# A change to a kernel

A Trainium2 kernel in raw Bass. Each change is traced through the code before it is run; then its result is given, and at the end why.

## The inputs

From the reference program:

~~~python
D_MODEL = 1024
BATCH = 1
SEQ = 1024
DEPTH = 2
DEC_BATCH = 8
DEC_SEQ = 4
PAST_LEN = 2048
PAGE_SIZE = 128
N_EVEN = (DEPTH + 1) // 2
N_ODD = DEPTH // 2
CONV_CH = D_MODEL // 2
CONV_W = 3
DA_HEADS = 4
DA_DIM = D_MODEL // (4 * DA_HEADS)
DA_WIDTH = 2 * DA_HEADS * DA_DIM
IN0 = 3 * CONV_CH + 3 * DA_WIDTH
ML_HEADS = 4
ML_DIM = D_MODEL // ML_HEADS
ML_CHUNK = 64
IN1 = 4 * D_MODEL + 2 * ML_HEADS
D_FF = -(-8 * D_MODEL // (3 * 256)) * 256
Q_BLOCK = 128
EPS = 1e-6
kernel_name = "hybrid_conv_diffattn_mlstm_decode_step"
_drawn_inputs = setup_inputs
def setup_inputs(seed: int = 0) -> dict:
    key = jax.random.key(seed)
    ks = jax.random.split(key, 24)
    n_pages = PAST_LEN // PAGE_SIZE
    n_used = DEC_BATCH * n_pages
    n_phys = n_used + n_used // 4
    def nrm(k, shape, scale):
        return jax.random.normal(k, shape, jnp.float32) * scale
    return {
        'x_prompt': nrm(ks[0], (BATCH, SEQ, D_MODEL), 1.0),
        'x_sample': nrm(ks[1], (DEC_BATCH, DEC_SEQ, D_MODEL), 1.0),
        'cache_k': nrm(ks[2], (N_EVEN, n_phys, PAGE_SIZE, DA_HEADS, 2 * DA_DIM), 1.0),
        'cache_v': nrm(ks[3], (N_EVEN, n_phys, PAGE_SIZE, DA_HEADS, 2 * DA_DIM), 1.0),
        'state_conv': nrm(ks[4], (N_EVEN, DEC_BATCH, CONV_W - 1, CONV_CH), 1.0),
        'state_C': nrm(ks[5], (N_ODD, DEC_BATCH, ML_HEADS, ML_DIM, ML_DIM), ML_DIM ** -0.5),
        'state_n': nrm(ks[6], (N_ODD, DEC_BATCH, ML_HEADS, ML_DIM), 1.0),
        'state_m': nrm(ks[7], (N_ODD, DEC_BATCH, ML_HEADS), 1.0),
        'page_table': jax.random.permutation(ks[8], n_phys)[:n_used].reshape(DEC_BATCH, n_pages).astype(jnp.int32),
        'norms': 1.0 + nrm(ks[9], (DEPTH, 4, D_MODEL), 0.05),
        'w_in0': nrm(ks[10], (N_EVEN, D_MODEL, IN0), D_MODEL ** -0.5),
        'conv_w0': nrm(ks[11], (N_EVEN, CONV_W, CONV_CH), CONV_W ** -0.5),
        'lam0': nrm(ks[12], (N_EVEN, 4, DA_DIM), 0.1),
        'subln_g0': 1.0 + nrm(ks[13], (N_EVEN, 2 * DA_DIM), 0.05),
        'w_out0': nrm(ks[14], (N_EVEN, D_MODEL, D_MODEL), D_MODEL ** -0.5),
        'w_in1': nrm(ks[15], (N_ODD, D_MODEL, IN1), D_MODEL ** -0.5),
        'b_if1': jnp.concatenate([nrm(ks[16], (N_ODD, ML_HEADS), 0.1),
                                  3.0 + nrm(ks[17], (N_ODD, ML_HEADS), 0.1)], axis=-1),
        'mh_g1': 1.0 + nrm(ks[18], (N_ODD, D_MODEL), 0.05),
        'w_out1': nrm(ks[19], (N_ODD, D_MODEL, D_MODEL), D_MODEL ** -0.5),
        'w_gu': nrm(ks[20], (DEPTH, D_MODEL, 2 * D_FF), D_MODEL ** -0.5),
        'w_down': nrm(ks[21], (DEPTH, D_FF, D_MODEL), D_FF ** -0.5),
    }
def setup_inputs(seed=0):
    import zlib
    import numpy as np
    out = dict(_drawn_inputs(seed))
    spreads = {}
    factors = {}
    for name, (base, spread) in spreads.items():
        noise = np.random.default_rng([zlib.crc32(name.encode()), seed]).standard_normal(out[name].shape)
        drawn = base * np.exp(spread * noise) if base else spread * noise
        out[name] = jnp.asarray(drawn.astype(out[name].dtype))
    for name, factor in factors.items():
        out[name] = (out[name] * factor).astype(out[name].dtype)
    return out
~~~

## The kernel

This version passes the check below. Parts that the changes do not touch are left out, as marked.

~~~python
import math
from collections import namedtuple
from contextlib import ExitStack
import concourse.bass as bass
from concourse import mybir
F32 = mybir.dt.float32
F16 = mybir.dt.float16
BF16 = mybir.dt.bfloat16
I32 = mybir.dt.int32
ALU = mybir.AluOpType
ACT = mybir.ActivationFunctionType
AX = mybir.AxisListType
ds = bass.ds
P = 128
D = 1024
KD = D // P
SEQ = 1024
NB, NS = 8, 4
TS = NB * NS
# ... lines 20 to 22 left out
CH = D // 2
HEADS = 4
HC = CH // P
PAGE = 128
NPG = 16
# ... lines 28 to 35 left out
RING = 16
# ... lines 37 to 40 left out
class Chain:
# ... lines 42 to 46 left out
    def mark(self, ins):
        self.n += 1
        ins.then_inc(self.sem, 1)
# ... lines 50 to 55 left out
def build(nc, x_p, x_s, cache_k, cache_v, state_conv, state_C, state_n, state_m, page_table, norms, w_in0,
# ... lines 57 to 59 left out
    with ctx:
# ... lines 61 to 69 left out
        ident = sb("ident", [P, P])
# ... lines 71 to 83 left out
        ps = ctx.enter_context(nc.psum_tensor("ps", [P, 8, 512], F32))
# ... lines 85 to 159 left out
        SIX = (0, 1, 2, 3, 4, 5)
        def add_load(src, k, n, raw):
            which, spans = {0: (0, "a"), 1: (1, "b"), "rows": (1, "d"), "both": (0, "ab")}[raw]
# ... lines 163 to 182 left out
        def add_visit(src, kt, role, n=P, k0=0, home=None):
# ... lines 184 to 208 left out
        def add_panel(v, by, ring=SIX):
            return [add_unit(v, by, g, ring=ring) for g in range(3)]
        def load_tile(sp, l):
            src, k, n, raw, which, turn, after, first = LOADS[l]
# ... lines 213 to 239 left out
        def split_hi(act, v):
            kt, n = VISITS[v][1:3]
# ... lines 242 to 254 left out
        def split_lo(dve, v):
            kt, n = VISITS[v][1:3]
# ... lines 257 to 277 left out
        def unit_part(pe, n, x, ks):
            v, col, g, bank, prev = UNITS[n][0:5]
            kt, w, m, k0 = VISITS[v].kt, VISITS[v].n, P, VISITS[v].k0
# ... lines 281 to 501 left out
        for i in range(HEADS):
            for first, by in ((3 * CH, "act"), (4 * CH, "dve"), (5 * CH, "act")):
                add_panel(add_visit(w_cols(w_in0[0], slice(first + i * P, first + i * P + P)), KD, ("in0",)), by,
                          ring=(6, 7) if i or first == 5 * CH else SIX if first == 3 * CH else (6, 7, 1))
        for i in range(HC):
            for first, by in ((CH, "act"), (2 * CH, "dve"), (0, "dve")):
                add_panel(add_visit(w_cols(w_in0[0], slice(first + i * P, first + i * P + P)), KD, ("in0",)), by,
                          ring=(7,) if i else (6, 7))
# ... lines 510 to 665 left out
        def act_chain(act, b, g):
            gg = 3 * b + g
            def root(a):
                act.wait_ge(rs_made[a], gg)
                if a and gg:
                    u_made(act, gg - 1, KD - 1)
                act.wait_ge(h_summed if a else y_summed, gg + 1)
                act.activation(rs_y[a], ps[:, 6 + a, 0:GW], ACT.Abs_reciprocal_sqrt, bias=eps_col[:, :]).then_inc(
                    rs_out[a], 1)
                act.wait_ge(rs_out[a], 2 * gg + 1)
                act.activation(rs_t[a], rs_y[a], ACT.Square).then_inc(rs_out[a], 1)
# ... lines 677 to 685 left out
            for k in range(0, KD, 2):
                h_made(act, gg, k)
                act.activation(ybuf[:, k:k + 2, cols(g)], hT[:, k:k + 2, cols(g)], ACT.Square).then_inc(hsq_ready, 1)
                yield
            act.wait_ge(h_part, PART_TURN[1, gg] + 1)
            act.activation(part_h, ps[:, 7, 0:GW], ACT.Copy, scale=1 / 32).then_inc(part_made, 1)
# ... lines 692 to 694 left out
            for j in range(4):
                act.wait_ge(t_ready, KD + 4 * gg + j + 1)
                act.activation(u[:, 0, 2 * j:2 * j + 2, cols(g)], ybuf[:, 2 * j:2 * j + 2, cols(g)],
                               ACT.Copy).then_inc(u_hi, 1)
                yield
        def dve_chain(dve, chain, b, g):
            gg = 3 * b + g
            def root(a):
                dve.wait_ge(rs_out[a], 2 * gg + 2)
                chain.link(dve.scalar_tensor_tensor(rs_t[a], ps[:, 6 + a, 0:GW], D * EPS, rs_t[a], ALU.add, ALU.mult))
                dve.scalar_tensor_tensor(rs[a], rs_t[a], -3.0, rs_y[a], ALU.add, ALU.mult).then_inc(rs_made[a], 1)
                dve.wait_ge(rs_made[a], gg + 1)
# ... lines 707 to 753 left out
        def act_last_units(act, b, g):
            for i, n in enumerate(PASS[b][g]):
                splits_hi(act, n)
                if UNITS[n].by == "act":
                    act.wait_ge(unit_done, n + 1)
                    act.activation(ybuf[:, i, cols(g)], ps[:, UNITS[n].bank, 0:GW], ACT.Copy, scale=1 / WS).then_inc(
# ... lines 760 to 783 left out
        def pe_passes(pe, b, x):
            for g in range(3):
                for i, n in enumerate(PASS[b][g]):
                    if b == 0 and g == 2 and i == 0:
                        pe.wait_ge(os_lo, 2)
# ... lines 789 to 937 left out
        def pe_ffn(pe, layer):
            for n in FFU[layer][12:]:
# ... lines 940 to 942 left out
                kind, _, half_, i = VISITS[UNITS[n].visit].role
# ... lines 944 to 950 left out
        def act_cast(act, layer, half_, i, m, turn):
            act.wait_ge(evac["dve"], turn)
            act.activation(hid[:, 0, i + m, :], arena[:, 21 + m, :], ACT.Copy).then_inc(hid_hi, 1)
        def act_product(act, n, pending):
            (kind, layer, half_, i, name, _, _), extra, mn = products[n]
            x, key = pair_psum(n), (layer, half_, i)
            if name in ("M1", "M6"):
                act.wait_ge(unit_done, n + 1)
                act.wait_ge(evac["dve"], extra["free"])
                act.activation(keep[name == "M6"], x, ACT.Copy).then_inc(evac["act"], 1)
            elif name == "M7":
# ... lines 962 to 967 left out
                act.activation((silu_of if kind == "gate" else up_of)(*mn), x, ACT.Copy).then_inc(evac["act"], 1)
# ... lines 969 to 1012 left out
        def act_t_job(act, n):
# ... lines 1014 to 1016 left out
            for a in range(2):
                act.wait_ge(evac["dve"], t_turn[n] + a)
                act.activation(t_of[:, 2 * a:2 * a + 2, 0, k, :], two(19 + a), ACT.Copy).then_inc(hid_hi, 1)
# ... lines 1020 to 1055 left out
        def act_ffn(act, units_):
            pending = []
            for n in units_:
# ... lines 1059 to 1068 left out
                if kind == "up":
                    drained(act, n)
                    act.activation(hid[:, 0, i, cols(g)], hidf[:, cols(g)], ACT.Copy).then_inc(hid_hi, 1)
# ... lines 1072 to 1079 left out
                if kind == "down":
                    act.activation(ybuf[:, i, cols(g)], ps[:, bank, 0:GW], ACT.Copy, scale=1 / WS).then_inc(
# ... lines 1082 to 1142 left out
        def act_outputs(act, g):
            for tt in OUT_TILES[g]:
                act.wait_ge(y_t, tt + 1)
                act.activation(out_rows(tt), flat(6, D), ACT.Copy).then_inc(y_ev, 1)
                yield
        def act_end(act):
# ... lines 1149 to 1161 left out
            for tt in (5, 7):
                act.wait_ge(y_t, tt + 1)
                act.activation(out_rows(tt), flat(2 * (tt - 5), D), ACT.Copy).then_inc(y_ev, 1)
# ... lines 1165 to 1182 left out
        ring = hT[:, :, :].rearrange("p a t -> p (a t)")[:, 0:RING * CH].rearrange("p (r c) -> p r c", r=RING)
# ... lines 1184 to 1188 left out
        v_own = arena[0:TS, 27, 0:CH].rearrange("p (h e) -> p h e", h=HEADS)
# ... lines 1190 to 1200 left out
        sm_max, sm_neg = small[:, 80:85], small[:, 85:86]
        sm_sum, sm_scale = small[:, 86:91], small[:, 91:92]
        o_ss, oz_x, oz_y, oz_z = (small[:, 92 + 4 * i:96 + 4 * i] for i in range(4))
        square_junk = small[:, 128:256]
        flat2 = lambda a: rows(a, 2).rearrange("p a t -> p (a t)")
        q_blk = arena[:, 19, 0:SEQ].rearrange("p (h b n) -> p h b n", h=HEADS, b=NB)
        probs = flat2(20)[:, 0:2 * SEQ + TS]
        wt = arena[:, 22, 0:SEQ].rearrange("p (k n) -> p k n", k=NPG)
        wt_own = arena[0:TS, 23, 0:64]
        comb = arena[:, 23, 64:128]
        kt = [arena[:, 24 + i, 0:SEQ].rearrange("p (h n) -> p h n", h=HEADS) for i in range(2)]
        o_sb = arena[:, 26, 0:CH].rearrange("p (b e) -> p b e", b=4)
        o_n = arena[:, 26, CH:2 * CH].rearrange("p (b e) -> p b e", b=4)
# ... lines 1214 to 1221 left out
        kv_stored = sem("kv_stored")
# ... lines 1223 to 1231 left out
        page_loaded = [sem(f"page_loaded{i}") for i in range(RING // 2)]
        page_used = sem("page_used")
        ids_loaded = sem("ids_loaded")
        kp_ev = [sem("kp_ev0"), sem("kp_ev1")]
        kp_used = sem("kp_used")
        own_t, max_ready, exps, comb_ready = sem("own_t"), sem("max_ready"), sem("exps"), sem("comb_ready")
        q_ready, o_zero = sem("q_ready"), sem("o_zero")
        wt_t, wt_dve, wt_act = sem("wt_t"), sem("wt_dve"), sem("wt_act")
        o_done, o_ev = sem("o_done"), sem("o_ev")
        oz_in, oz_out, os_ready, os_t = sem("oz_in"), sem("oz_out"), sem("os_ready"), sem("os_t")
        os_hi, os_lo = sem("os_hi"), sem("os_lo")
        x_moved = sem("x_moved")
        spilled, restored = sem("spilled"), sem("restored")
        def act_proj0(act, v0, v1_):
            later = None
            for n in range(VISITS[v0].units[0], VISITS[v1_].units[-1] + 1):
# ... lines 1248 to 1250 left out
                if later is not None:
# ... lines 1252 to 1254 left out
                    act.activation(mix[:, 0, UNITS[later].visit // 3 - HEADS, cols(UNITS[later].g)],
                                   y_b[:, cols(UNITS[later].g)], ACT.Copy).then_inc(yb_hi, 1)
# ... lines 1257 to 1262 left out
                if v >= CXB and m == 0:
                    act.wait_ge(unit_done, n + 1)
                    act.wait_ge(gate_c_used, h - HEADS)
                    act.activation(gate_c[:, cols(g)], ps[:, bank, 0:GW], ACT.Copy, scale=1 / WS).then_inc(
                        evac["act"], 1)
                yield
            if later is not None:
                drained(act, later)
                act.activation(mix[:, 0, UNITS[later].visit // 3 - HEADS, cols(UNITS[later].g)],
                               y_b[:, cols(UNITS[later].g)], ACT.Copy).then_inc(yb_hi, 1)
# ... lines 1273 to 1380 left out
        def pe_head(pe, h):
# ... lines 1382 to 1404 left out
            for j, src in enumerate((vT, kT)):
                ins = pe.transpose(ps[0:TS, 4, j * P:(j + 1) * P], src[:, h, SEQ:T], ident[:, :])
# ... lines 1407 to 1413 left out
            for i in range(8):
                for which in next_scores(h, i):
                    pe_scores(pe, *which)
                for p_ in range(2 if i >= 4 else 1):
# ... lines 1418 to 1427 left out
                    for j in range(4 * p_, min(i + 1, 4 * p_ + 4)):
                        ins = pe.transpose(ps[:, 4, (j % 4) * P:(j % 4 + 1) * P],
                                           prob[2 * (i % 2)][:, j * P:(j + 1) * P], ident[:, :])
# ... lines 1431 to 1446 left out
        def act_exp(act, h, i, c):
# ... lines 1448 to 1453 left out
            act.activation(prob[n % 4][:, 0:(i + 1) * P], score_cols(i, c)[:, 0:(i + 1) * P], ACT.Exp,
                           bias=neg_mx[:, n % 4:n % 4 + 1],
                           accum_out=lsum[:, h % 2, i, c:c + 1]).then_inc(p_ready, 1)
# ... lines 1457 to 1459 left out
        def act_tail(act, h, half_):
            act.wait_ge(at_t, 2 * h + half_ + 1)
            act.activation(mix[:, 0, HC + h, 512 * half_:512 * half_ + 512], ps[:, 5, :], ACT.Copy,
                           scale=gains[:, GS:GS + 1]).then_inc(at_hi, 1)
        def act_head(act, h):
# ... lines 1465 to 1469 left out
            act.wait_ge(kv_stored, 32 * h)
            for j in range(2):
                act.wait_ge(vk_t, 5 * h + j + 1)
                act.activation(v_nat[:, 512 * j:512 * j + 512], ps[:, 4 + j, :], ACT.Copy).then_inc(v_ev, 1)
# ... lines 1474 to 1478 left out
            act.activation(kv_s_nat[1][:, h, :], ps[0:TS, 4, 0:P], ACT.Copy).then_inc(v_ev, 1)
# ... lines 1480 to 1484 left out
            for i in range(8):
# ... lines 1486 to 1488 left out
                act.activation(prob_t[i % 2][:, 0:w], ps[:, 4, 0:w], ACT.Copy).then_inc(pt_ev["act"], 1)
# ... lines 1490 to 1497 left out
                act.activation(att[:, i * P:(i + 1) * P], ps[:, 5, 0:P], ACT.Copy)
                act.activation(square_junk, ps[:, 5, 0:P], ACT.Square,
                               accum_out=ssum[:, h % 2, i:i + 1]).then_inc(pv_ev, 1)
# ... lines 1501 to 1505 left out
        def dve_maxima(dve, h, i):
            for c in range(2):
                n = 2 * i + c
                dve.wait_ge(s_done, 16 * h + n + 1)
                dve.tensor_reduce(neg_mx[:, n % 4:n % 4 + 1], score_cols(i, c)[:, 0:(i + 1) * P], AX.X, ALU.max,
# ... lines 1511 to 1536 left out
        def dve_head(dve, chain, h):
# ... lines 1538 to 1545 left out
            dve.wait_ge(kv_stored, 32 * h)
# ... lines 1547 to 1563 left out
            for i in range(8):
                for which in next_scores(h, i):
                    dve_maxima(dve, *which)
# ... lines 1567 to 1574 left out
                    for hh, ii in next_scores(h, i):
                        dve_mixed(dve, chain, hh, ii)
                yield
        def dve_queries(dve, chain):
            chain.link(dve.memset(arena[:, 19, 0:SEQ], 0.0))
            for b in range(NB):
                for c in range(2):
                    n = 8 * (b % 4) + 4 * c
# ... lines 1583 to 1592 stand in the diff
                eng.wait_ge(page_used, f - RING + 1)
            eng.dma_start(ring[:, f % RING, :], cache[0, ds(page, 1), :, :, :].rearrange("a t h e -> (a t) (h e)")
                         ).then_inc(page_loaded[f % RING // 2], 16)
        def sp_samples(sp):
# ... lines 1597 to 1618 stand in the diff
                load_tile(sp, v + 4)
                for _ in range(6):
                    yield
        def pe_samples(pe):
            def page_ready(f):
                pe.wait_ge(page_loaded[f % RING // 2], 32 * (f // RING + 1))
            yield
            for half_ in range(2):
                pe_tail(pe, HEADS - 1, half_)
                yield
            pe.wait_ge(pt_ev["act"], 8 * HEADS)
            pe.wait_ge(pt_ev["dve"], 4 * HEADS)
# ... lines 1631 to 1662 stand in the diff
                    for b in range(4 * r_, 4 * r_ + 4):
                        ins = pe.matmul(ps[32 * h:32 * h + 32, 4, 0:TS], q_blk[:, h, b, :], kT[:, h, SEQ:T],
                                        start=False, stop=(b % 4 == 3), skip_group_check=True)
                ins.then_inc(own_t, 1)
                yield
                yield
                pe.wait_ge(comb_ready, r_ + 1)
                pe.matmul(ps[0:TS, 4, 0:64], probs[:, 2 * SEQ:2 * SEQ + TS], comb, start=True, stop=True).then_inc(wt_t, 1)
                for p in range(8):
                    ins = pe.matmul(ps[:, 5, 64 * p:64 * p + 64], probs[:, P * p:P * p + P], comb, start=True, stop=True)
                ins.then_inc(wt_t, 1)
                yield
                pe.wait_ge(wt_dve, 2 * r_ + 1)
                for p in range(8):
                    ins = pe.matmul(ps[:, 4, 64 * p:64 * p + 64], probs[:, P * (p + 8):P * (p + 9)], comb, start=True,
# ... lines 1678 to 1726 stand in the diff
                    act.activation(probs[:, 512 * j:512 * j + 512], ps[:, j, :], ACT.Exp, bias=sm_neg,
                                   accum_out=sm_sum[:, j:j + 1]).then_inc(exps, 1)
                act.activation(probs[:, 2 * SEQ:2 * SEQ + TS], ps[:, 4, 0:TS], ACT.Exp, bias=sm_neg,
                               accum_out=sm_sum[:, 4:5]).then_inc(exps, 1)
                yield
                act.wait_ge(wt_t, 3 * r_ + 2)
# ... lines 1733 to 1756 stand in the diff
            dve.wait_ge(v_ev, 3 * HEADS)
            dve.wait_ge(kv_stored, 32 * HEADS)
            chain.mark(dve.tensor_copy(v_own, kv_s_nat[1]))
            for v in (CXB + 1, CXB + 2):
                drained(dve, last_unit(v))
            dve.memset(ps[:, 6, :], 0.0).then_inc(o_zero, 1)
            dve.wait_ge(const_ready, 3)
            chain.mark(dve.tensor_reduce(part[:, 0:1], pick[:, 0, :], AX.X, ALU.add))
            chain.link(dve.tensor_reduce(part[:, 1:2], pick[:, 1, :], AX.X, ALU.add))
            chain.mark(dve.scalar_tensor_tensor(part[:, 2:3], part[:, 1:2], neg_lam, part[:, 0:1], ALU.mult, ALU.add))
            chain.link(dve.tensor_tensor(pick[:, 0, :], pick[:, 0, :], pick[:, 1, :], ALU.add))
            yield
# ... lines 1769 to 1788 stand in the diff
                yield
                dve.wait_ge(exps, 5 * r_ + 5)
                chain.link(dve.tensor_reduce(sm_scale, sm_sum, AX.X, ALU.add))
                chain.link(dve.reciprocal(sm_scale, sm_scale))
                chain.link(dve.tensor_tensor(sm_scale, sm_scale, part[:, 2:3], ALU.mult))
                dve.tensor_scalar(comb, pick[:, 0, :], sm_scale, None, ALU.mult).then_inc(comb_ready, 1)
                yield
                dve.wait_ge(wt_t, 3 * r_ + 1)
                dve.tensor_copy(wt_own, ps[0:TS, 4, 0:64]).then_inc(wt_dve, 1)
                yield
# ... lines 1799 to 1815 stand in the diff
                    ins = dve.scalar_tensor_tensor(
                        mix[:, 1, HC + h, t].rearrange("p (b t) -> p b t", b=4),
# ... lines 1818 to 1824 stand in the diff
        def wo_part(i, g):
            return u_row.rearrange("p a t -> p (a t)").rearrange("p (s g t) -> p s g t", s=2 * KD, g=3)[
                :, 2 * i:2 * i + 2, g, :]
        flat_rows = lambda a, n: rows(a, n).rearrange("p a t -> p (a t)")
        wk = flat_rows(16, 3)[:, 0:NTT * MLD].rearrange("p (c d) -> p c d", c=NTT)
        ML1 = MLD + 2
        vn = flat_rows(19, 3)[:, 0:NTT * ML1].rearrange("p (c e) -> p c e", c=NTT)
# ... lines 1832 to 1892 left out
        def pe_gate_columns(pe):
            pe.wait_ge(rows_ready, 1)
            drained(pe, holder_of_0)
            for k, src in enumerate((aa, we, e_row)):
                for c in range(NTT):
                    w = P if c < NTT - 1 else TS
                    ins = pe.transpose(ps[0:w, 0, (k * NTT + c) * HEADS:(k * NTT + c + 1) * HEADS],
                                       src[:, c * P:c * P + w], ident[0:HEADS, 0:HEADS])
            ins.then_inc(col_t, 1)
        def act_first_heads(act):
            act.wait_ge(gate_loaded, 32)
            for n in WAVE[1]:
# ... lines 1905 to 1913 left out
                elif role[2] < 2:
                    act.activation(q_of[0][:, role[2], cols(g)], ps[:, bank, 0:GW], ACT.Copy, scale=1 / WS).then_inc(
# ... lines 1916 to 1936 left out
        def dve_gate_zeros(dve, chain):
# ... lines 1938 to 1940 left out
            chain.mark(dve.memset(samples(reset)[:, :, 0:1], 0.0))
            chain.mark(dve.memset(m_prev[:, 0:1], 0.0))
            chain.mark(dve.memset(acol[:, :, :, :], 0.0))
            chain.mark(dve.memset(hT[:, 6, 0:2 * 288], 0.0))
        def dve_gates(dve, chain):
# ... lines 1946 to 1965 left out
            for t in range(NS):
# ... lines 1967 to 1970 left out
            chain.mark(dve.tensor_copy(m_last[:, 0:8], chunks(m_row)[:, :, P - 1]))
            chain.link(dve.tensor_copy(m_last[:, 8:16], samples(m_row)[:, :, NS - 1]))
            dve.tensor_tensor(chunks(we), chunks(aa), m_last[:, 0:8].rearrange("p (c a) -> p c a", a=1).to_broadcast(
                [HEADS, 8, P]), ALU.subtract)
            dve.tensor_tensor(samples(we), samples(aa), m_last[:, 8:16].rearrange("p (c a) -> p c a", a=1)
                              .to_broadcast([HEADS, NB, NS]), ALU.subtract)
# ... lines 1977 to 1979 left out
            dve.tensor_tensor(samples(i_row), m_prev[:, 8:16].rearrange("p (c a) -> p c a", a=1).to_broadcast(
                [HEADS, NB, NS]), samples(m_row), ALU.subtract)
# ... lines 1982 to 1985 left out
            dve.tensor_copy(m_out[:, 1:1 + NB], samples(mt)[:, :, NS - 1]).then_inc(r_dve, 1)
        def dve_gate_columns(dve, chain):
# ... lines 1988 to 1990 left out
            chain.mark(dve.tensor_copy(acol[0:TS, :, 8:9, :], ps[0:TS, 0, 0:3 * NTT * HEADS].rearrange(
                "p (k c h) -> p k c h", k=3, c=NTT)[:, :, 8:9, :]))
            chain.mark(dve.memset(vn[:, :, MLD:ML1], 1.0))
# ... lines 1994 to 1996 left out
        def act_qkvo(act, h):
            for n in qkvo_units(h):
# ... lines 1999 to 2005 left out
                if m not in (2, 3):
                    act.wait_ge(unit_done, n + 1)
                    act.activation((q_of[h % 2], k1, v1, o1)[m // 2][:, m % 2, cols(g)], ps[:, UNITS[n].bank, 0:GW],
                                   ACT.Sigmoid if m >= 6 else ACT.Copy, scale=1 / WS).then_inc(evac["act"], 1)
# ... lines 2010 to 2024 left out
        def pe_halves(pe, units_, x):
            for n in units_:
                kt = VISITS[UNITS[n].visit].kt
# ... lines 2028 to 2047 left out
        def act_chunk(act, chain, h):
            def tokens(t, out):
                n, bank = (t, 5) if out is vn else (5 + t, 5 - t % 2)
                act.wait_ge(vn_t, 10 * h + n + 1)
                if t < 4:
                    act.activation(out[:, 2 * t:2 * t + 2, 0:MLD],
                                   ps[:, bank, :].rearrange("p (a e) -> p a e", a=2), ACT.Copy).then_inc(vn_ev, 1)
                else:
                    act.activation(out[0:TS, 8, 0:MLD], ps[0:TS, bank, 0:MLD], ACT.Copy).then_inc(vn_ev, 1)
            def normaliser(b):
# ... lines 2058 to 2060 left out
                act.activation(cs[b % CSL][:, :, MLD:ML1], n_h[:, b, :].rearrange("p (k a) -> p k a", a=1).to_broadcast(
                    [P, 2, ML1 - MLD]), ACT.Copy).then_inc(nc_ready, 1)
            def statistics(c):
# ... lines 2064 to 2067 left out
                act.activation(junk[0:w, :], hc[0:w, c, :], ACT.Square, bias=neg_mean[0:w, c:c + 1],
                               accum_out=sqs[0:w, c:c + 1]).then_inc(stat_ready, 1)
# ... lines 2070 to 2111 left out
        def pe_chunk(pe, h):
# ... lines 2113 to 2221 left out
            for k in range(2):
                pe.transpose(ps[:, 2 + 3 * k, 0:TS], hc[0:TS, 8, k * P:(k + 1) * P],
                             ident[0:TS, 0:TS]).then_inc(hs_t, 1)
            yield
        def dve_chunk(dve, chain, h):
# ... lines 2227 to 2234 left out
            def outputs(c, bank):
                w = P if c < NTT - 1 else TS
                den, d_, r_ = ps[0:w, bank, MLD:MLD + 1], den_[0:w, :], rec_[c % 2][0:w, :]
                chain.link(dve.tensor_tensor(d_, den, a_h[0:w, 2, c:c + 1], ALU.max))
                chain.link(dve.scalar_tensor_tensor(d_, den, -1.0, d_, ALU.mult, ALU.max))
                chain.link(dve.reciprocal(r_, d_))
                dve.scalar_tensor_tensor(hc[0:w, c, :], ps[0:w, bank, 0:MLD], r_, hc[0:w, c, :], ALU.mult,
                                         ALU.mult).then_inc(hc_ready, 1)
# ... lines 2243 to 2250 left out
            def scaled(c, w):
                return dve.tensor_scalar(hc[0:w, c, :], hc[0:w, c, :], neg_mean[0:w, c:c + 1],
                                         roots[0:w, 2, c:c + 1], ALU.add, ALU.mult)
# ... lines 2254 to 2270 left out
            def batch_state(b):
# ... lines 2272 to 2278 left out
                ins.then_inc(n_made, 1) if b == NB - 1 else chain.mark(ins)
# ... lines 2280 to 2344 left out
            scaled(8, TS).then_inc(hs_ready, 1)
# ... lines 2346 to 2379 left out
        def _(sp):
            for tt in range(NTT):
                w = P if tt < NTT - 1 else TS
                src = x_p[0, tt * P:tt * P + w, :] if tt < NTT - 1 else x_s.rearrange("b t d -> (b t) d")
                if tt % 2 == 0:
                    sp.dma_start(arena[0:w, tt, 0:D], src).then_inc(x_loaded[tt], 16)
            sp.dma_start(gains_nat[0:64, :], norms.rearrange("l n (k p) -> (l n k) p", p=P)).then_inc(gain_loaded, 16)
            sp.dma_start(gains_nat[64:72, :], mh_g1.rearrange("a (k p) -> (a k) p", p=P)).then_inc(gain_loaded, 16)
            sp.dma_start(gains_nat[72:73, :], subln_g0).then_inc(gain_loaded, 16)
            sp.dma_start(gains_nat[73:85, :], conv_w0.rearrange("a w (k p) -> (a w k) p", p=P)).then_inc(gain_loaded, 16)
            sp.dma_start(sc_nat, state_conv.rearrange("a b t c -> (a b t) c")).then_inc(gain_loaded, 16)
            sp.dma_start(n_rows, state_n.rearrange("a b h (k p) -> (a b h k) p", p=P)).then_inc(gain_loaded, 16)
            for v in range(2):
                load_tile(sp, v)
            sp.dma_start(lam_rows, lam0.rearrange("a f d -> a (f d)").partition_broadcast(P)).then_inc(lam_loaded, 16)
            sp.dma_start(page_ids[:, :], page_table.rearrange("(a b) n -> a (b n)", a=1)).then_inc(ids_loaded, 16)
# ... lines 2396 to 2401 left out
            sp.wait_ge(ids_loaded, 16)
            sp.wait_ge(x_moved, 16)
            sp.wait_ge(t_ready, KD)
# ... lines 2405 to 2412 left out
            for tt in range(NTT):
                w = P if tt < NTT - 1 else TS
                if tt in (6, 8):
                    sp.wait_ge(x_ev, NTT + (1 if tt == 6 else 2))
                else:
                    sp.wait_ge(y_ev, 7 if tt == 7 else tt + 1)
                dst = y_p[0, tt * P:tt * P + w, :] if tt < NTT - 1 else y_s.rearrange("b t d -> (b t) d")
                sp.dma_start(dst, out_rows(tt)[0:w, :]).then_inc(out_done, 16)
            sp.wait_ge(out_done, 16 * NTT)
        @block.gpsimd
        def _(pool):
# ... lines 2424 to 2463 left out
            for h in range(HEADS):
                for ev, src, dst, n in ((v_ev, v_nat, v_p, 2), (k_ev, k_nat, k_p, 2)):
                    pool.wait_ge(ev, 3 * h + n)
                    pool.dma_start(dst[0, 0].rearrange("(c p) h e -> p c h e", p=P)[:, :, h:h + 1, :],
                                   src.rearrange("p (c a e) -> p c a e", c=8, a=1)).then_inc(kv_stored, 16)
# ... lines 2469 to 2475 left out
            pool.wait_ge(page_used, 2 * NB * NPG)
# ... lines 2477 to 2536 left out
            pool.wait_ge(kv_stored, 32 * HEADS)
# ... lines 2538 to 2541 left out
        def _(act):
# ... lines 2543 to 2546 left out
            for tt in range(NTT):
# ... lines 2548 to 2551 left out
                ins = act.activation(sq[tt % 2][0:w, 0:D], arena[0:w, tt, 0:D], ACT.Square,
                                     accum_out=roots[0:w, 3, tt:tt + 1])
# ... lines 2554 to 2575 left out
        def _(dve):
# ... lines 2577 to 2603 left out
            dve.tensor_reduce(lam_e, lam_prod.rearrange("p (f d) -> p f d", f=2), AX.X, ALU.add).then_inc(lam_ready, 1)
# ... lines 2605 to 2613 left out
            dve.wait_ge(kv_stored, 32 * HEADS)
# ... lines 2615 to 2625 left out
        def _(pe):
# ... lines 2627 to 2693 left out
~~~

## The check

Each version is built for the chip and then run in the instruction-level simulator with its race detector on. The run must end, and the outputs must be finite and agree with the reference within bounds. A version can fail by a data race, a semaphore race, a deadlock, NaN or inf, wrong values, a read of memory that it has not written, or a refusal by the build. The simulator fills memory that was never written with NaN and refuses most reads of bytes that still belong to an earlier tile.

## Change 1, to the kernel above

~~~diff
--- before.py
+++ after.py
@@ -1583,10 +1583,23 @@
                     ins = dve.tensor_copy(q_blk[64 * c:64 * c + 64, :, b, n:n + NS],
                                           qT[64 * c:64 * c + 64, :, SEQ + NS * b:SEQ + NS * b + NS])
             ins.then_inc(q_ready, 1)
-        ROUND_FILL = ((1, 0, 0, 0, 0, 0, 0, 0) * 4 + (2, 2, 2, 2) + (1, 0, 0) * 10 + (1, 0) + (1, 1, 1))
-        SAMPLE_FILL = (1, 1, 0) + ROUND_FILL * 2
+        SAMPLE_FILL = ((1, 1, 0) + (1, 0, 0, 0, 0) * 6 + (0, 0) + (2, 2, 2, 2) + (1, 0, 0, 0, 0) * 6 + (0, 0) +
+                       (2, 2, 2, 2) + (1, 1, 0) * 10 + (1, 0) + (1, 1, 1))
+        FINISH_AT = 8
+        def page_of(f):
+            if f < 64:
+                return 0, 0, f
+            if f >= 192:
+                return 1, 1, f - 192
+            q, e = (f - 64) // 4, (f - 64) % 4
+            return (0, 1, 2 * q + e) if e < 2 else (1, 0, 2 * q + e - 2)
+        def key_page(r_, q):
+            return 64 + 4 * q if r_ else 2 * q
+        def value_page(r_, q):
+            return 192 + 2 * q if r_ else 66 + 4 * q
         def load_page(eng, f):
-            cache, b, p = (cache_k, cache_v)[f // 64 % 2], 4 * (f // 128) + f // NPG % 4, f % NPG
+            which, r_, n = page_of(f)
+            cache, b, p = (cache_k, cache_v)[which], 4 * r_ + n // NPG, n % NPG
             page = eng.value_load(page_ids[0:1, b * NPG + p:b * NPG + p + 1], min_val=0,
                                  max_val=cache_k.shape[1] - 1)
             if f >= RING:
@@ -1597,22 +1610,13 @@
             f = RING
             for _ in range(3):
                 yield
-            for _ in range(2):
-                for _ in range(32):
-                    if f // 2 % 2 == 0 and f < 2 * NB * NPG:
-                        load_page(sp, f)
-                        load_page(sp, f + 1)
-                    f += 2
-                    yield
-                for _ in range(4):
-                    yield
-                for _ in range(32):
-                    if f // 2 % 2 == 0 and f < 2 * NB * NPG:
-                        load_page(sp, f)
-                        load_page(sp, f + 1)
-                    f += 2
-                    yield
-                for _ in range(3):
+            for n, pairs_ in ((32, 1), (4, 0), (32, 2), (4, 0), (32, 1), (3, 0)):
+                for _ in range(n):
+                    for _ in range(pairs_):
+                        if f // 2 % 2 == 0 and f < 2 * NB * NPG:
+                            load_page(sp, f)
+                            load_page(sp, f + 1)
+                        f += 2
                     yield
         def sp_proj0(sp, v0, v1_):
             for v in range(v0, v1_ + 1):
@@ -1631,32 +1635,32 @@
             pe.wait_ge(at_hi, 2 * HEADS)
             pe.wait_ge(at_lo, 2 * HEADS)
             pe.wait_ge(q_ready, 1)
-            for r_ in range(2):
-                def scores(q):
-                    n, b, j = 32 * r_ + q, 4 * r_ + q // 8, q % 8
-                    pe.wait_ge(kp_ev[0], n + 1)
-                    pe.wait_ge(kp_ev[1], n + 1)
-                    pe.wait_ge(exps, 5 * r_)
+            def scores(r_, q):
+                n, b, j = 32 * r_ + q, 4 * r_ + q // 8, q % 8
+                pe.wait_ge(kp_ev[0], n + 1)
+                pe.wait_ge(kp_ev[1], n + 1)
+                pe.wait_ge(exps, 5 * r_)
+                for h in range(HEADS):
+                    ins = pe.matmul(ps[32 * h:32 * h + 32, j // 2, 256 * (j % 2):256 * (j % 2) + 256],
+                                    q_blk[:, h, b, :], kt[n % 2][:, h, :], start=(b % 4 == 0 and j % 2 == 0),
+                                    stop=(b % 4 == 3), skip_group_check=True)
+                ins.then_inc(kp_used, 1)
+            def keys(r_, q):
+                if r_:
+                    pe.wait_ge(wt_act, 1)
+                    pe.wait_ge(wt_dve, 2)
+                for e in range(2):
+                    f = key_page(r_, q) + e
+                    page_ready(f)
+                    pe.wait_ge(kp_ev[e], 32 * r_ + q)
                     for h in range(HEADS):
-                        ins = pe.matmul(ps[32 * h:32 * h + 32, j // 2, 256 * (j % 2):256 * (j % 2) + 256],
-                                        q_blk[:, h, b, :], kt[n % 2][:, h, :], start=(b % 4 == 0 and j % 2 == 0),
-                                        stop=(b % 4 == 3), skip_group_check=True)
-                    ins.then_inc(kp_used, 1)
-                if r_:
-                    pe.wait_ge(os_lo, 1)
-                for q in range(32):
-                    for e in range(2):
-                        f = 128 * r_ + 2 * q + e
-                        page_ready(f)
-                        pe.wait_ge(kp_ev[e], 32 * r_ + q)
-                        for h in range(HEADS):
-                            ins = pe.transpose(ps[:, 4 + e, h * P:(h + 1) * P], ring[:, f % RING, h * P:(h + 1) * P],
-                                               ident[:, :])
-                        ins.then_inc(page_used, 1)
-                    if q:
-                        scores(q - 1)
-                    yield
-                scores(31)
+                        ins = pe.transpose(ps[:, 4 + e, h * P:(h + 1) * P], ring[:, f % RING, h * P:(h + 1) * P],
+                                           ident[:, :])
+                    ins.then_inc(page_used, 1)
+                if q:
+                    scores(r_, q - 1)
+            def middle(r_):
+                scores(r_, 31)
                 pe.matmul(ps[:, 4, 0:TS], smask[:, r_, :], ident[0:TS, 0:TS], start=True, stop=False,
                           skip_group_check=True)
                 for h in range(HEADS):
@@ -1678,49 +1682,76 @@
                                     stop=True)
                 ins.then_inc(wt_t, 1)
                 yield
+            def values(r_, q):
+                b = q // 8
                 pe.wait_ge(o_zero, 1)
                 pe.wait_ge(o_ev, r_)
-                for q in range(32):
-                    b = q // 8
-                    pe.wait_ge(wt_act, r_ + 1)
-                    pe.wait_ge(wt_dve, 2 * r_ + 2)
-                    for e in range(2):
-                        f, p = 128 * r_ + 64 + 2 * q + e, (2 * q + e) % NPG
-                        page_ready(f)
-                        for h in range(HEADS):
-                            n = 16 * h + NS * b
-                            ins = pe.matmul(ps[32 * h:32 * h + NS, 6, b * P:(b + 1) * P], wt[:, p, n:n + NS],
-                                            ring[:, f % RING, h * P:(h + 1) * P], start=(p == 0), stop=False,
-                                            skip_group_check=True)
-                        ins.then_inc(page_used, 1)
-                    if q % 8 == 7:
-                        for h in range(HEADS):
-                            n = 16 * h + NS * b
-                            ins = pe.matmul(ps[32 * h:32 * h + NS, 6, b * P:(b + 1) * P], wt_own[:, n:n + NS],
-                                            v_own[:, h, :], start=False, stop=True, skip_group_check=True)
-                        ins.then_inc(o_done, 1)
-                    yield
-                yield
-                yield
+                pe.wait_ge(wt_act, r_ + 1)
+                pe.wait_ge(wt_dve, 2 * r_ + 2)
+                for e in range(2):
+                    f, p = value_page(r_, q) + e, (2 * q + e) % NPG
+                    page_ready(f)
+                    for h in range(HEADS):
+                        n = 16 * h + NS * b
+                        ins = pe.matmul(ps[32 * h:32 * h + NS, 6, b * P:(b + 1) * P], wt[:, p, n:n + NS],
+                                        ring[:, f % RING, h * P:(h + 1) * P], start=(p == 0), stop=False,
+                                        skip_group_check=True)
+                    ins.then_inc(page_used, 1)
+                if q % 8 == 7:
+                    for h in range(HEADS):
+                        n = 16 * h + NS * b
+                        ins = pe.matmul(ps[32 * h:32 * h + NS, 6, b * P:(b + 1) * P], wt_own[:, n:n + NS],
+                                        v_own[:, h, :], start=False, stop=True, skip_group_check=True)
+                    ins.then_inc(o_done, 1)
+            def finish(r_):
                 pe.wait_ge(os_ready, r_ + 1)
+                if r_:
+                    pe.wait_ge(os_lo, 1)
                 for b in range(4):
                     ins = pe.transpose(ps[:, 4, b * P:(b + 1) * P], o_n[:, b, :], ident[:, :])
                 ins.then_inc(os_t, 1)
-                yield
+            for q in range(32):
+                keys(0, q)
+                yield
+            for _ in middle(0):
+                yield
+            for q in range(32):
+                keys(1, q)
+                values(0, q)
+                yield
+            for _ in middle(1):
+                yield
+            for q in range(32):
+                values(1, q)
+                if q == FINISH_AT:
+                    finish(0)
+                yield
+            yield
+            yield
+            finish(1)
+            yield
         def act_samples(act):
             act_tail_root(act, HEADS - 1)
             yield
             for half_ in range(2):
                 act_tail(act, HEADS - 1, half_)
                 yield
-            for r_ in range(2):
-                for q in range(32):
-                    n = 32 * r_ + q
-                    act.wait_ge(page_used, 128 * r_ + 2 * q + 1)
-                    act.wait_ge(kp_used, max(n - 1, 0))
-                    act.activation(kt[n % 2][:, :, 0:P], ps[:, 4, :].rearrange("p (h e) -> p h e", h=HEADS),
-                                   ACT.Copy).then_inc(kp_ev[0], 1)
-                    yield
+            def keys(r_, q):
+                n = 32 * r_ + q
+                act.wait_ge(page_used, key_page(r_, q) + 1)
+                act.wait_ge(kp_used, max(n - 1, 0))
+                act.activation(kt[n % 2][:, :, 0:P], ps[:, 4, :].rearrange("p (h e) -> p h e", h=HEADS),
+                               ACT.Copy).then_inc(kp_ev[0], 1)
+            def outputs(r_):
+                act.wait_ge(o_done, 4 * r_ + 4)
+                act.wait_ge(kv_stored, 32 * HEADS)
+                act.activation(o_sb.rearrange("p b e -> p (b e)"), ps[:, 6, :], ACT.Copy)
+                for b in range(4):
+                    ins = act.activation(o_n[:, b, :], ps[:, 6, b * P:(b + 1) * P], ACT.Square, accum_out=o_ss[:, b:b + 1])
+                ins.then_inc(o_ev, 1)
+            def middle(r_):
+                if r_:
+                    outputs(0)
                 yield
                 act.wait_ge(max_ready, r_ + 1)
                 for j in range(4):
@@ -1733,24 +1764,37 @@
                 act.activation(wt[:, 0:8, :].rearrange("p k n -> p (k n)"), ps[:, 5, :], ACT.Copy).then_inc(wt_act, 1)
                 yield
                 yield
-                for q in range(32):
-                    yield
-                act.wait_ge(o_done, 4 * r_ + 4)
-                act.wait_ge(kv_stored, 32 * HEADS)
-                act.activation(o_sb.rearrange("p b e -> p (b e)"), ps[:, 6, :], ACT.Copy)
-                for b in range(4):
-                    ins = act.activation(o_n[:, b, :], ps[:, 6, b * P:(b + 1) * P], ACT.Square, accum_out=o_ss[:, b:b + 1])
-                ins.then_inc(o_ev, 1)
-                yield
+            def root(r_):
                 act.wait_ge(oz_in, r_ + 1)
                 act.activation(oz_y, oz_x, ACT.Abs_reciprocal_sqrt).then_inc(oz_out, 1)
-                yield
+            def finish(r_):
                 act.wait_ge(os_t, r_ + 1)
                 t = slice(SEQ + 16 * r_, SEQ + 16 * r_ + 16)
                 act.activation(mix[:, 0, HC:KD, t].rearrange("p h (b t) -> p h b t", b=4),
                                ps[:, 4, :].rearrange("p (b h x) -> p h b x", b=4, h=HEADS)[:, :, :, 0:NS], ACT.Copy,
                                scale=gains[:, GS:GS + 1]).then_inc(os_hi, 1)
-                yield
+            for q in range(32):
+                keys(0, q)
+                yield
+            for _ in middle(0):
+                yield
+            for q in range(32):
+                keys(1, q)
+                yield
+            for _ in middle(1):
+                yield
+            for q in range(32):
+                if q == FINISH_AT - 4:
+                    root(0)
+                if q == FINISH_AT + 1:
+                    finish(0)
+                yield
+            outputs(1)
+            yield
+            root(1)
+            yield
+            finish(1)
+            yield
         def dve_samples(dve, chain):
             dve_tail_sum(dve, chain, HEADS - 1)
             dve_tail_root(dve, chain, HEADS - 1)
@@ -1769,20 +1813,19 @@
             for half_ in range(2):
                 dve_tail(dve, HEADS - 1, half_)
                 yield
-            for r_ in range(2):
-                def bank_max(j):
-                    dve.wait_ge(kp_used, 32 * r_ + 26 + 2 * j)
-                    chain.mark(dve.tensor_reduce(sm_max[:, j:j + 1], ps[:, j, :], AX.X, ALU.max))
-                for q in range(32):
-                    n = 32 * r_ + q
-                    dve.wait_ge(page_used, 128 * r_ + 2 * q + 2)
-                    dve.wait_ge(kp_used, max(n - 1, 0))
-                    dve.tensor_copy(kt[n % 2][:, :, P:2 * P],
-                                    ps[:, 5, :].rearrange("p (h e) -> p h e", h=HEADS)).then_inc(kp_ev[1], 1)
-                    if q in (27, 29, 31):
-                        bank_max((q - 27) // 2)
-                    yield
-                bank_max(3)
+            def bank_max(r_, j):
+                dve.wait_ge(kp_used, 32 * r_ + 26 + 2 * j)
+                chain.mark(dve.tensor_reduce(sm_max[:, j:j + 1], ps[:, j, :], AX.X, ALU.max))
+            def keys(r_, q):
+                n = 32 * r_ + q
+                dve.wait_ge(page_used, key_page(r_, q) + 2)
+                dve.wait_ge(kp_used, max(n - 1, 0))
+                dve.tensor_copy(kt[n % 2][:, :, P:2 * P],
+                                ps[:, 5, :].rearrange("p (h e) -> p h e", h=HEADS)).then_inc(kp_ev[1], 1)
+                if q in (27, 29, 31):
+                    bank_max(r_, (q - 27) // 2)
+            def middle(r_):
+                bank_max(r_, 3)
                 dve.wait_ge(own_t, r_ + 1)
                 chain.link(dve.tensor_reduce(sm_max[:, 4:5], ps[:, 4, 0:TS], AX.X, ALU.max))
                 dve.tensor_reduce(sm_neg, sm_max, AX.X, ALU.max, negate=True).then_inc(max_ready, 1)
@@ -1799,17 +1842,16 @@
                 dve.wait_ge(wt_t, 3 * r_ + 3)
                 dve.tensor_copy(wt[:, 8:16, :].rearrange("p k n -> p (k n)"), ps[:, 4, :]).then_inc(wt_dve, 1)
                 yield
-                for q in range(32):
-                    yield
-                yield
+            def root(r_):
                 dve.wait_ge(o_ev, r_ + 1)
                 dve.tensor_scalar(oz_x, o_ss, P * EPS, None, ALU.add).then_inc(oz_in, 1)
+            def scaled(r_):
                 dve.wait_ge(oz_in, r_ + 1)
                 dve.wait_ge(oz_out, r_ + 1)
                 newton(dve, chain, oz_x, oz_y, oz_z)
                 dve.tensor_tensor(o_n, o_sb, oz_z.rearrange("p (b a) -> p b a", a=1).to_broadcast([P, 4, P]),
                                   ALU.mult).then_inc(os_ready, 1)
-                yield
+            def finish(r_):
                 dve.wait_ge(os_hi, r_ + 1)
                 for h in range(HEADS):
                     t = slice(SEQ + 16 * r_, SEQ + 16 * r_ + 16)
@@ -1818,7 +1860,30 @@
                         ps[:, 4, :].rearrange("p (b h x) -> p h b x", b=4, h=HEADS)[:, h, :, 0:NS], gains[:, GS:GS + 1],
                         mix[:, 0, HC + h, t].rearrange("p (b t) -> p b t", b=4), ALU.mult, ALU.subtract)
                 ins.then_inc(os_lo, 1)
-                yield
+            for q in range(32):
+                keys(0, q)
+                yield
+            for _ in middle(0):
+                yield
+            for q in range(32):
+                keys(1, q)
+                yield
+            for _ in middle(1):
+                yield
+            for q in range(32):
+                if q == FINISH_AT - 5:
+                    root(0)
+                if q == FINISH_AT - 2:
+                    scaled(0)
+                if q == FINISH_AT + 2:
+                    finish(0)
+                yield
+            yield
+            root(1)
+            scaled(1)
+            yield
+            finish(1)
+            yield
         hn = mix
         q_of = (rows(8, 2), arena[:, 3:8:4, :])
         k1, v1, o1 = rows(10, 2), rows(12, 2), rows(14, 2)
~~~

### Trace

1. Hunks in order.
- Fill table: new `SAMPLE_FILL`, new `FINISH_AT = 8`, and `page_of`, `key_page`, `value_page`. `load_page` now takes its cache and page from `page_of(f)`.
- `sp_samples`: one loop over (steps, pairs), with two pairs per step in the middle stretch.
- `pe_samples`: round 1 keys (banks 4, 5; scores in 0-3) run beside round 0 values (bank 6). The start of round 1 waits on `wt_act`, `wt_dve` instead of `os_lo`. `finish(0)` moves into round 1 values.
- `act_samples`: `outputs(0)` moves to the head of `middle(1)`, and `root(0)`, `finish(0)` go to q = 4 and 9.
- `dve_samples`: `root(0)`, `scaled(0)`, `finish(0)` go to q = 3, 6, 10.

2. Step counts. PE yields 3+32+4+32+4+32+3 = 110. ACT gives 3, 32, 4, 32, 4, 32, 3. DVE gives the same. SP gives 3+32+4+32+4+32+3 = 110. `SAMPLE_FILL` has length 3+(30+2)+4+(30+2)+4+(30+2)+3 = 110. Its sum is 2+6+8+6+8+20+1+3 = 54, and the old one is 2+2*(4+8+10+1+3) = 54. No fill unit is lost.

3. Page map. f=0..63 gives K, round 0, page f. f=64 gives (0,1,0), f=66 gives (1,0,0), f=128 gives q=16 and (0,1,32), and f=191 gives q=31, e=3 and (1,0,63). f=192 gives (1,1,0) and f=255 gives (1,1,63). Readers: `key_page(1,16)` = 128, whose batch is 4+32//16 = 6; `scores` uses b = 4+16//8 = 6. `value_page(0,31)` = 190, pages 62 and 63, p = 14, 15 of b = 3. Every index from 0 to 255 occurs once and PE meets them in ascending order: 64, 65 (keys), 66, 67 (values), 68.

4. Is a ring slot overwritten early? `load_page` waits `page_used >= f - RING + 1`. Increments follow page order on PE, one per page, on the last instruction that reads it; the Trainium skill's TensorE page says matmuls start and complete in program order. So f=80 waits for 65, which only page 64 can complete. `page_ready` waits `32 * (f // RING + 1)`: two DMAs of 16 per slot pair. The next pair's first load needs page f used, which already lies behind the full 32, so a partial count cannot mislead it.

5. Does SP stay far enough ahead? First stretch: f=16+2q waits for at most 2q+2, reached by `keys(0,q)`. Middle stretch: f starts at 80; step q handles 80+4q and tests 82+4q, loading only the former, which waits for 66+4q, reached by `keys(1,q)`. It is needed at step q+4. Last stretch: f=208+2q waits for 194+2q, reached by `values(1,q)`; the `f < 2 * NB * NPG` guard stops at 256. The lead in the middle is four steps rather than eight. Weight loads share SP's queue, and the body of `load_tile` is left out, as is the gpsimd loop. Printed lines show no cycle, but the smaller lead remains an open margin.

6. Key copies. Entering `keys(1,q)` the count is 64+4q. ACT waits `key_page + 1` = 65+4q, after the first page's transposes; DVE waits 66+4q. For q=0, n=32, both also wait `kp_used >= 31`, meaning scores n=30, the previous reader of `kt[0]`, are done. PE's `scores(1,q-1)` waits both `kp_ev` at 32+q. q=31 is scored in `middle(1)`, waiting for 64. The counts agree.

7. Is removing `os_lo` before round 1 keys unsafe for banks 4 and 5? Their last round 0 readers are ACT's copy of bank 5 (`wt_act` 1), DVE's `wt_own` (`wt_dve` 1) and DVE's copy of bank 4 (`wt_dve` 2). `pe.wait_ge(wt_act, 1)` and `pe.wait_ge(wt_dve, 2)` cover all three. Banks 0-3 are covered by `pe.wait_ge(exps, 5 * r_)`, since those exps follow the maxima.

8. Could round 1 overwrite `wt` while `values(0,31)` reads it? ACT writes `wt[:, 0:8]` after `wt_t >= 5`, DVE writes `wt_own` after `wt_t >= 4` and the other half after 6. All these come from PE matmuls issued after `values(0,31)`, and in-order completion closes it. `probs` in round 1 needs `max_ready >= 2`, which needs `own_t >= 2`, later on PE than round 0's reads of `probs`.

9. Bank 6. `values(0,q)` increments `o_done` at q=7, 15, 23, 31. `outputs(0)` waits for 4 and ends in `o_ev` 1; `values(1,0)` waits `o_ev >= 1`. During the read PE works in other banks. `start=(p == 0)` clears bits of a whole bank per quadrant, but each earlier batch's group has received its `wt_own` term by then, and data is kept. Does ACT waiting here block PE? `values(0,31)` needs nothing of ACT's `middle(1)`, so no cycle forms.

10. Delayed finish of round 0. DVE q=3 waits `o_ev` 1; ACT q=4 waits `oz_in` 1; DVE q=6 waits `oz_out` 1 and raises `os_ready`; PE q=8 waits it; ACT q=9 waits `os_t`; DVE q=10 waits `os_hi`. Each dependency points to an earlier step. PE writes bank 4 at q=8: the last reader is DVE's round 1 copy, and `values(1,0)` has already waited `wt_dve >= 4`. `finish(1)` waits `os_lo >= 1`, so DVE's late read of bank 4 is finished.

11. Can `outputs(1)` overwrite `o_sb`, `o_n` or `o_ss` too early? ACT has passed `finish(0)`, which waits `os_t >= 1`; that follows PE's reads of `o_n`, which follow `os_ready`, DVE's last read of `o_sb`. `o_ss` was read before `oz_in` 1, which ACT awaited in `root(0)`. `oz_x` is rewritten in `root(1)` after `oz_out` 1, and `oz_y` after `oz_in` 2, which follows DVE's `os_hi` wait in `finish(0)`, hence after the newton step.

12. Overlap of live buffers: `o_sb` and `o_n` in tile 26, `kt` in 24-25, `probs` in 20-21, `wt` in 22, `comb` and `wt_own` in 23, `v_own` in 27. `o_ss` and `oz_*` occupy columns 92-107 of `small`, and `sm_*` columns 80-91. Nothing new coincides. Instruction shapes and dtypes are unchanged, and later `pe.wait_ge(os_lo, 2)` is still reached with two increments.

13. End of the samples: ACT `outputs(1)`, then `root(1)`; DVE `root(1)` and `scaled(1)` one yield later; PE `finish(1)` after two. The placement equals the former one. The riskiest new access is PE's transposes into banks 4 and 5 in `keys(1,0)`, closed by `pe.wait_ge(wt_dve, 2)` with `pe.wait_ge(wt_act, 1)`. The residual doubt is a queue cycle between SP's weight loads and the four-step page lead, which printed lines do not show. The forecast is a pass.

Verdict before the run: it passes the check (chance of passing: 83 in 100).

### Result

The version passed the check. It also gave the right result on a Trainium2 chip.

## Why change 1 passed

A near version failed with a data race:

~~~text
PsumBankConflict: PSUM bank conflict (core 0): PE WRITE(ps) and the earlier DVE READ(ps) both use PSUM bank 4, partitions 0-31, and nothing orders them: the earlier instruction is DVE instruction #406 and engine PE is only synchronized with DVE instructions through #405.
Prior Instruction I-10514 : DVE TensorCopy wait:S[wt_t]>=3 out=[dt.float32@arena_set+23744:[[29568, 128], [1, 512]]] in=[dt.float32@ps_set+2048:[[4096, 128], [1, 512]]]  update:S[wt_dve]++1
[cut]
~~~

From that version to this one:

~~~diff
--- before.py
+++ after.py
@@ -1647,4 +1647,7 @@
                 ins.then_inc(kp_used, 1)
             def keys(r_, q):
+                if r_:
+                    pe.wait_ge(wt_act, 1)
+                    pe.wait_ge(wt_dve, 2)
                 for e in range(2):
                     f = key_page(r_, q) + e
~~~

The most fragile place is PE's entry into round 1. The old code waited `pe.wait_ge(os_lo, 1)` before transposing keys, and `os_lo` came after every round 0 read of banks 4 and 5. The change moves `finish(0)` into the round 1 values, so that wait cannot stay there, yet `keys(1, 0)` writes `ps[:, 4 + e, ...]` straight after `middle(0)`.

Two lines replace it. `pe.wait_ge(wt_dve, 2)` follows DVE's `wt_own` copy and its copy of bank 4 into `wt[:, 8:16, :]`. `pe.wait_ge(wt_act, 1)` follows ACT's copy of bank 5 into `wt[:, 0:8, :]`.

The near version lacks exactly these lines. Its message names a DVE TensorCopy waiting `S[wt_t]>=3`, reading 512 columns of bank 4 and incrementing `wt_dve`: the round 0 copy. PE was synchronized only through #405. The PE instruction is not printed; it is likely the e = 0 transpose of `keys(1, 0)`. The wait inside `values(0, 0)` comes after that transpose on PE, too late. The printed part of the message, which is cut, does not name the bank 5 pair against ACT.

Rule, from the message and the PSUM page: two engines on one bank and quadrant must be ordered. The page adds that the hardware does not arbitrate.

The trace in hindsight. The forecast was right. Step 7 decided it: it found the removed `os_lo` wait, listed the last round 0 readers of banks 4 and 5, and closed them with the same two waits that separate the near version from this one. Step 5 left open whether the four-step page lead could form a cycle with SP's weight loads, since `load_tile` and the gpsimd loop are left out; the passing run and the chip result settle that doubt for this version.

To carry over. When a phase is moved later and the semaphore wait it fed is dropped, list the last reader of each PSUM bank the next phase writes, and check that a wait on each of those reads stands before the first write, not merely later in the same step.
